# A change to a kernel

A Trainium2 kernel in raw Bass. Each change is traced through the code before it is run; then its result is given, and at the end why.

## The inputs

From the reference program:

~~~python
D_MODEL = 1024
BATCH = 1
SEQ = 256
DEPTH = 2
CHUNK = 64
N_MIXERS = 2
N_POOL_LAYERS = (DEPTH + 1) // 2
N_ATTN_LAYERS = DEPTH // 2
RMS_EPS = 1e-6
POOL_WINDOWS = (2, 4, 8, 16)
POOL_GROUPS = len(POOL_WINDOWS)
POOL_GW = D_MODEL // POOL_GROUPS
N_HEADS = 8
HEAD_DIM = 64
D_ATTN = N_HEADS * 2 * HEAD_DIM
Q_BLOCK = 128
ATTN_SCALE = HEAD_DIM ** -0.5
SUBLN_EPS = 1e-5
NEG_INF = -1e30
N_GROUPS = 4
EXPERTS_PER_GROUP = 8
N_EXPERTS = N_GROUPS * EXPERTS_PER_GROUP
TOP_K = 2
D_EXPERT = 512
DISPATCH_BLOCK = 256
kernel_name = "hybrid_pool_diffattn_hiermoe"
_drawn_inputs = setup_inputs
def setup_inputs(seed: int = 0) -> dict:
    key = jax.random.key(seed)
    ks = jax.random.split(key, 24)
    f32 = jnp.float32
    D = D_MODEL
    def nrm(k, shape, scale):
        return jax.random.normal(k, shape, f32) * scale
    return {
        "x": nrm(ks[0], (BATCH, SEQ, D), 1.0),
        "norm_mix_g": 1.0 + nrm(ks[1], (DEPTH, D), 0.02),
        "norm_ffn_g": 1.0 + nrm(ks[2], (DEPTH, D), 0.02),
        "pool_w": nrm(ks[3], (N_POOL_LAYERS, POOL_GROUPS, POOL_GW, POOL_GW), POOL_GW ** -0.5),
        "pool_scale": 1.0 + nrm(ks[4], (N_POOL_LAYERS, D), 0.02),
        "attn_wq": nrm(ks[5], (N_ATTN_LAYERS, D, D_ATTN), D ** -0.5),
        "attn_wk": nrm(ks[6], (N_ATTN_LAYERS, D, D_ATTN), D ** -0.5),
        "attn_wv": nrm(ks[7], (N_ATTN_LAYERS, D, D_ATTN), D ** -0.5),
        "attn_wo": nrm(ks[8], (N_ATTN_LAYERS, D_ATTN, D), D_ATTN ** -0.5),
        "attn_lq1": nrm(ks[9], (N_ATTN_LAYERS, HEAD_DIM), 0.1),
        "attn_lk1": nrm(ks[10], (N_ATTN_LAYERS, HEAD_DIM), 0.1),
        "attn_lq2": nrm(ks[11], (N_ATTN_LAYERS, HEAD_DIM), 0.1),
        "attn_lk2": nrm(ks[12], (N_ATTN_LAYERS, HEAD_DIM), 0.1),
        "attn_subln_g": 1.0 + nrm(ks[13], (N_ATTN_LAYERS, 2 * HEAD_DIM), 0.02),
        "moe_wg": nrm(ks[14], (DEPTH, D, N_GROUPS), D ** -0.5),
        "moe_bg": nrm(ks[15], (DEPTH, N_GROUPS), 0.01),
        "moe_we": nrm(ks[16], (DEPTH, D, N_EXPERTS), D ** -0.5),
        "moe_be": nrm(ks[17], (DEPTH, N_EXPERTS), 0.01),
        "moe_w1": nrm(ks[18], (DEPTH, N_EXPERTS, D, D_EXPERT), D ** -0.5),
        "moe_w3": nrm(ks[19], (DEPTH, N_EXPERTS, D, D_EXPERT), D ** -0.5),
        "moe_w2": nrm(ks[20], (DEPTH, N_EXPERTS, D_EXPERT, D), D_EXPERT ** -0.5),
        "final_g": 1.0 + nrm(ks[21], (D,), 0.02),
    }
def setup_inputs(seed=0):
    import zlib
    import numpy as np
    out = dict(_drawn_inputs(seed))
    spreads = {}
    factors = {'attn_lq1': 5.111,
     'attn_lk1': 8.0,
     'attn_subln_g': 10.373,
     'moe_bg': 9.282,
     'moe_be': 3.298,
     'final_g': 7.547,
     'attn_lq2': 8.0,
     'attn_lk2': 8.0}
    for name, (base, spread) in spreads.items():
        noise = np.random.default_rng([zlib.crc32(name.encode()), seed]).standard_normal(out[name].shape)
        drawn = base * np.exp(spread * noise) if base else spread * noise
        out[name] = __import__('jax').numpy.asarray(drawn.astype(out[name].dtype))
    for name, factor in factors.items():
        out[name] = (out[name] * factor).astype(out[name].dtype)
    return out
~~~

## The kernel

This version passes the check below. Parts that the changes do not touch are left out, as marked.

~~~python
import math
from contextlib import ExitStack
import numpy as np
import concourse.bass as bass
from concourse import mybir
F32 = mybir.dt.float32
I32 = mybir.dt.int32
ALU = mybir.AluOpType
ACT = mybir.ActivationFunctionType
AX = mybir.AxisListType.X
P = 128
S, D = 256, 1024
TH = S // P
KT = D // P
NH, HD = 8, 64
NG, EPG = 4, 8
NE = NG * EPG
F = 512
JT = F // P
SB = 32
NB = 2
CAP = SB * NB
PASSES = S // CAP
E4 = P // SB
# ... lines 25 to 31 stand in the diff
RING = 8
CH = 4096
CPE = 3
ACH = 8
WINDOWS = (2, 4, 8, 16)
RMS_EPS, SUB_EPS = 1e-6, 1e-5
BIG = 1024.0
PEN = 1e30
LAM_INIT = 0.8 - 0.6 * math.exp(-0.3)
LW = P + S
NR = NG + NE
assert GPB % 2 == 0 and NGRP % 2 == 0
assert (CPE * NE) % RING == 0 and ACH % RING == 0 and (CPE * BODY) % RING == 0
C_ID, C_U, C_ONE, C_DIST = 0, P, 2 * P, 3 * P
C_IOTA = C_DIST + LW
C_PLACE = C_IOTA + CAP
C_GROUP = C_PLACE + NE
C_BAND = C_GROUP + NE
# ... lines 50 to 59 left out
    for half, at, keys in ((0, 0, P), (1, P, S)):
# ... lines 61 to 69 left out
        at = C_BAND + g * BW
# ... lines 71 to 73 left out
def build(nc, x, norm_mix_g, norm_ffn_g, pool_w, pool_scale, wq, wk, wv, wo, lq1, lk1, lq2, lk2, subln_g,
          moe_wg, moe_bg, moe_we, moe_be, moe_w1, moe_w3, moe_w2, final_g, consts, out):
    with ExitStack() as ctx:
        def sb(name, shape, dt=F32):
            return ctx.enter_context(nc.sbuf_tensor(name, shape, dt))
        def sem(name):
            return ctx.enter_context(nc.semaphore(name))
        ring = sb("ring", [P, RING, CH])
# ... lines 82 to 84 left out
        late = sb("late", [P, 2048])
        spare = sb("spare", [P, CH])
        gain = late[:, 0:D]
        gcol = sb("gcol", [P, 3, KT])
        rrow = late[:, D:D + 2 * S].rearrange("p (a s) -> p a s", a=2)
# ... lines 90 to 94 left out
        lam4 = late[:, 1536:1536 + 4 * HD].rearrange("p (a d) -> p a d", a=4)
        subg = late[:, 1792:1792 + 2 * HD]
# ... lines 97 to 100 left out
        cnt = sb("cnt", [P, NE + NGRP + 2], I32)
# ... lines 102 to 125 left out
        sg = work[:, 4608:5632].rearrange("p (m b f) -> p m b f", m=4, b=NB)
# ... lines 127 to 135 left out
        ps = ctx.enter_context(nc.psum_tensor("ps", [P, 8, 512], F32))
# ... lines 137 to 141 left out
        LOGITS, RANKS = (5, 7), (6, 5)
        gu_ps = ps[:, 5, :].rearrange("p (b m f) -> p b m f", b=NB, m=2)
        gt_ps = ps[:, 4, :].rearrange("p (b s) -> p b s", b=NB)
        y_ps = ps[:, 6, :].rearrange("p (b n) -> p b n", b=NB)
        gt4_ps = ps[:, 7, :].rearrange("p (b s) -> p b s", b=NB)
        loaded = [sem(f"loaded{i}") for i in range(RING)]
        s_w = sem("s_w")
        s_x = [sem("s_x0"), sem("s_x1")]
        s_c, s_band, s_pw, s_wraw, s_rb, s_lam = (sem(n) for n in ("s_c", "s_band", "s_pw", "s_wraw", "s_rb", "s_lam"))
        s_rows = sem("s_rows")
        s_bc, s_bcc = sem("s_bc"), sem("s_bcc")
        s_wr = sem("s_wr")
        gain_in, gcol_in = sem("gain_in"), sem("gcol_in")
        s_diag, s_rr = sem("s_diag"), sem("s_rr")
        s_out = sem("s_out")
        s_aside = sem("s_aside")
        s_g4, s_gt4, s_gtc4 = sem("s_g4"), sem("s_gt4"), sem("s_gtc4")
        s_wave, s_go, s_xa = sem("s_wave"), sem("s_go"), sem("s_xa")
# ... lines 160 to 165 stand in the diff
        s_h = sem("s_h")
        s_r = sem("s_r")
        s_hn = sem("s_hn")
        s_mix, s_po = sem("s_mix"), sem("s_po")
        s_mixT = [sem("s_mixT_v"), sem("s_mixT_a")]
        s_tr = sem("s_tr")
        s_hT = [sem("s_hT_v"), sem("s_hT_a")]
        s_lg, s_A, s_rk, s_route = sem("s_lg"), sem("s_A"), sem("s_rk"), sem("s_route")
        s_count, s_place0 = sem("s_count"), sem("s_place0")
        s_dg, s_eg = sem("s_dg"), sem("s_eg")
        s_v = sem("s_v")
        s_a = sem("s_a")
        s_z = sem("s_z")
        s_vp = sem("s_vp")
        s_vs = [sem("s_vs_v"), sem("s_vs_a")]
        s_q, s_qc = sem("s_q"), sem("s_qc")
        s_k = sem("s_k")
        s_S, s_L, s_ex, s_p = sem("s_S"), sem("s_L"), sem("s_ex"), sem("s_p")
# ... lines 184 to 188 left out
        STEPS = ("onehot", "gated", "xg", "xgc", "gu", "exp", "den", "sig", "gh", "act", "actT", "y", "yc_v", "yc_a",
# ... lines 190 to 196 left out
        def use_before(layer):
            return layer * (CPE * NE + ACH) // RING
        def chunk_parts(layer, e, j):
            if j < 2:
                return (moe_w1, moe_w3)[j][layer, e, :, :].rearrange("(p k) n -> p (k n)", k=KT)
            return moe_w2[layer, e, :, :].rearrange("(p j) n -> p (j n)", j=JT)
        EARLY_C, ASIDE_C = RING + CPE - 1, CPE - 1
        SPARE_C, FILL_C, LATE_C = 2 * CPE - 1, RING + 2 * CPE - 1, 3 * CPE - 1
        LAST_C = CPE * (NE - 1)
        def swapped(e):
            return (CPE * e) % RING == RING - 1
# ... lines 208 to 216 left out
        def _(sp):
            def load(slot, src, signal):
                dst = ring[:, slot, :]
                if len(src.shape) == 3:
                    dst = dst.rearrange("p (k n) -> p k n", k=src.shape[1])
                sp.dma_start(dst, src).then_inc(signal, 16)
            def load_half(layer, c, half, signal):
                cols = slice(2048 * half, 2048 * half + 2048)
                sp.dma_start(ring[:, c % RING, cols], chunk_parts(layer, c // CPE, c % CPE)[:, cols]).then_inc(signal, 16)
            def row(dst, src):
                return sp.dma_start(dst, src.to_broadcast([P] + list(src.shape[1:])))
            for r, g in enumerate((norm_mix_g[0:1, :], pool_scale[0:1, :])):
                sp.dma_start(rows[32 * r:32 * r + 1, :], g).then_inc(s_rows, 16)
            for t in range(TH):
                sp.dma_start(x_sb[:, t, :], x[0, t * P:(t + 1) * P, :]).then_inc(s_x[t], 16)
            sp.dma_start(band, consts[:, C_BAND:C_ALL]).then_inc(s_band, 16)
            sp.dma_start(pw, pool_w[0].rearrange("g (c p) d -> p g c d", p=P)).then_inc(s_pw, 16)
            sp.dma_start(cst[:, :], consts[:, 0:C_BAND]).then_inc(s_c, 16)
            for i, g in enumerate((norm_mix_g[1, :], norm_ffn_g[0, :], norm_ffn_g[1, :])):
                sp.dma_start(gcol[:, i, :], g.rearrange("(p k) -> p k", k=KT)).then_inc(gcol_in, 16)
            sp.dma_start(wg_raw, moe_wg.rearrange("l (p k) n -> p l (k n)", k=KT)).then_inc(s_wraw, 16)
            sp.dma_start(we_raw, moe_we.rearrange("l (p k) n -> p l (k n)", k=KT)).then_inc(s_wraw, 16)
            for layer in range(2):
                row(rb[:, layer, 0:NG], moe_bg[layer:layer + 1, :]).then_inc(s_rb, 16)
                row(rb[:, layer, NG:NR], moe_be[layer:layer + 1, :]).then_inc(s_rb, 16)
            used = (main["gu"], main["gu"], main["y"])
            w2_aside = chunk_parts(1, 0, CPE - 1)
            attn_used = ((s_vp, 2), (s_vp, 2), (s_q, NH), (s_q, NH), (s_q, NH), (s_q, NH), (s_wo, 4), (s_wo, 4))
            for layer in range(2):
                if layer == 1:
                    sp.dma_start(spare[:, :], chunk_parts(1, 1, CPE - 1)).then_inc(s_spare, 16)
                for slot in range(RING):
                    if layer == 1 and slot == RING - 2:
# ... lines 250 to 256 stand in the diff
                    load(slot, chunk_parts(layer, c // CPE, c % CPE), loaded[slot])
                if layer == 1:
                    sp.wait_ge(s_lg, 4)
                    sp.dma_start(aside[0], w2_aside[:, 0:2048]).then_inc(s_aside, 16)
                steady = CPE * BODY
                def stream(it, c):
                    e, j = divmod(c - RING, CPE)
                    sp.wait_ge(used[j], it * BODY + (layer * NE + e + 1))
# ... lines 265 to 271 stand in the diff
                        load_half(layer, c, 0, s_first)
                        sp.wait_ge(used[(c + 1 - RING) % CPE], layer * NE + (c + 1 - RING) // CPE + 1)
                        load_half(layer, c + 1, 0, s_first)
                        for j in range(2):
                            load_half(layer, c + j, 1, loaded[(c + j) % RING])
                        sp.wait_ge(used[(c + 2 - RING) % CPE], layer * NE + (c + 2 - RING) // CPE + 1)
                        load_half(layer, c + 2, 0, s_fill)
                        load_half(layer, c + 2, 1, loaded[(c + 2) % RING])
                    elif c < LAST_C and (layer == 0 or c not in (EARLY_C, FILL_C)):
                        stream(ITERS - 1, c)
                if layer == 1:
                    row(gain[:, :], final_g.rearrange("(a d) -> a d", a=1)).then_inc(gain_in, 16)
                fb = more[layer]
                sp.wait_ge(s_route, layer + 1)
                most = sp.value_load(cnt[0:1, NE + NGRP:NE + NGRP + 1], min_val=0, max_val=S)
                with sp.If(most > CAP):
                    sp.wait_ge(main["y"], NE * (layer + 1))
                    with sp.Fori(0, PASSES - 1) as m:
                        with sp.If(most > CAP * m + CAP):
                            with sp.Fori(0, NE) as e:
                                n = m * NE + e
                                for j in range(CPE):
                                    load(j, chunk_parts(layer, e, j), fb[f"wl{j}"])
                                sp.wait_ge(fb["y"], n + 1)
                                sp.sem_inc(fb["passed"], 1)
                if layer == 0:
                    for c in range(ACH):
                        e, j = divmod(CPE * NE - RING + c, CPE)
                        sp.wait_ge(used[j], e + 1)
                        load(c, attn_parts(c), loaded[c])
# ... lines 302 to 304 left out
            for t in range(TH):
                for i in range(2):
                    sp.wait_ge(s_h, 2 + 2 * t + i + 1)
                    cols = slice(512 * i, 512 * (i + 1))
                    sp.dma_start(out[0, t * P:(t + 1) * P, cols], h_sb[:, t, cols]).then_inc(s_out, 16)
            sp.wait_ge(s_out, 64)
# ... lines 311 to 317 left out
        def _(pe):
# ... lines 319 to 327 left out
            def keep_clock(products, bank):
                for _ in range(products):
                    pe.matmul(ps[:, bank, :], zero, cst[:, 0:512], start=True, stop=True)
# ... lines 331 to 364 left out
            def first_blocks(layer, t):
# ... lines 366 to 368 left out
                else:
                    pe.wait_ge(main["onehot"], layer * (NGRP + 1) + 1)
# ... lines 371 to 378 left out
            def other_blocks(layer):
                pe.wait_ge(s_route, layer + 1)
                most = pe.value_load(cnt[0:1, NE:NE + 1], min_val=0, max_val=S)
                with pe.If(most > SB):
                    pe.wait_ge(main["xgc"], (layer * (NGRP + 1) + 1) * E4)
# ... lines 384 to 386 left out
            def group(s, g, u, placed, rounds, fullest, tokens, chunk, gates_of, first=False, last=None, short=False):
# ... lines 388 to 395 left out
                def expert(k):
                    n1 = g * E4 + k + 1
                    count = None if short else tokens(k)
                    by_halves = last is not None and k == E4 - 1
                    if by_halves:
                        pe.wait_ge(s_first, 32 * (last + 1))
                        lo, hi = sorted((LAST_C % RING, (LAST_C + 1) % RING))
                    else:
                        lo, hi = sorted((chunk(k, 0), chunk(k, 1)))
                    w = ring[:, lo:hi + 1:hi - lo, :].rearrange("p m (k n) -> p m k n", k=KT)
                    def gate_up(b, kts):
                        for kt in kts:
                            if k == 0 and b == 0 and kt % KPR == 0:
                                pe.wait_ge(s["xgc"], rounds + (kt // KPR + 1 - E4))
                            for j in range(JT):
                                mm = pe.matmul(gu_ps[SB * j:SB * (j + 1), b, :, :], xg[:, u, kt, b, k, :],
                                               w[:, :, kt, P * j:P * (j + 1)], start=(kt == 0 and b == 0),
                                               stop=(kt == KT - 1), skip_group_check=True)
# ... lines 414 to 423 stand in the diff
                        pe.wait_ge(s["onehot"], placed + 1)
                    else:
                        pe.wait_ge(s["xgc"], rounds + k)
                    if k == 2 and last is None:
                        pe.wait_ge(s["gtc"], gates_of)
                    gather(s["xg"], 1 - u, k)
                    if last is not None:
                        pe.wait_ge(s_g4, last * E4 + k + 1)
                        for b in range(1 if short else NB):
                            for t in range(TH):
                                mm = pe.transpose(gt4_ps[:, b, t * P:(t + 1) * P],
                                                  gated4[:, t, b, :, :].rearrange("p i s -> p (i s)"), ident)
                        mm.then_inc(s_gt4, 1)
                    elif k == E4 - 1:
                        keep_clock(FILL_LAST, 7)
                    if k == 1 and last is None:
                        pe.wait_ge(s["gated"], gates_of)
                        pe.wait_ge(s["xgc"], rounds + k + 1)
# ... lines 442 to 446 left out
                    pe.wait_ge(s["actT"], n1)
                    if k > 0:
                        for half in ("yc_v", "yc_a"):
                            pe.wait_ge(s[half], n1 - 1)
# ... lines 451 to 458 left out
                    def outputs(w):
                        down(w, 0, range(0, 2))
                        if by_halves:
                            chunk(k, 2)
                        down(w, 0, range(2, 3))
                        second_block(count, lambda: down(w, 1, range(0, 4)))
                        down(w, 0, range(3, 4)).then_inc(s["y"], 1)
                    def from_ring():
                        if by_halves:
                            pe.wait_ge(s_fill, 16 * (last + 1))
                            slot = (LAST_C + 2) % RING
                        else:
                            slot = chunk(k, 2)
                        outputs((ring[:, slot, 0:2048], ring[:, slot, 2048:4096]))
                    if first and k == 0:
                        pe.wait_ge(s_aside, 32)
                        outputs(aside)
                    elif first and k == 1:
                        pe.wait_ge(s_spare, 16)
# ... lines 478 to 484 stand in the diff
                        scatter_one(k, n1, count)
                        if k < TH:
                            for i in range(2):
                                pe.matmul(acc[:, k, i, :], ident, x_sb[:, k, 512 * i:512 * (i + 1)], start=False, stop=False,
                                          skip_group_check=True)
                    if k == E4 - 2:
                        keep_clock(FILL_NEXT, 7)
                    if k == E4 - 1 and last is None:
                        keep_clock(FILL_LAST, 7)
                def wave(b, swap):
                    for i in range(4):
                        r, t = slice(SB * i, SB * (i + 1)), (i + swap) % 2
                        mm = pe.matmul(acc[:, t, i // 2, 256 * (i % 2):256 * (i % 2 + 1)], gateT[r, b, t * P:(t + 1) * P],
                                       y4[r, b, :], start=False, stop=False, skip_group_check=True)
                    return mm
                def scatter_one(k, n1, count):
                    pe.wait_ge(s_gtc4, last * E4 + k + 1)
                    pe.wait_ge(s["yc_v"], n1)
                    if short:
                        pe.sem_inc(s_wave1, 2)
                    else:
                        with pe.If(count > SB):
                            pe.wait_ge(s["yc_a"], n1)
# ... lines 508 to 528 left out
                most = None if short else fullest()
# ... lines 530 to 533 left out
                elif most is None:
                    scatter(NB)
                else:
                    with pe.If(most > SB):
                        scatter(NB)
                    with pe.Else():
                        scatter(1)
            def experts(layer):
                u0 = use_before(layer)
                other_blocks(layer)
                def one_group(gg, short):
                    g = layer * NGRP + gg
                    def fullest():
                        return pe.value_load(cnt[0:1, NE + gg:NE + gg + 1], min_val=0, max_val=S)
                    def tokens(k):
                        e = gg * E4 + k
                        return pe.value_load(cnt[0:1, e:e + 1], min_val=0, max_val=S)
                    def chunk(k, j):
# ... lines 552 to 569 stand in the diff
                with pe.Fori(0, PASSES - 1) as m:
                    with pe.If(most > CAP * m + CAP):
                        first_gather(fb, m * (NGRP + 1) + 1)
                        with pe.Fori(0, NGRP // 2) as pair:
                            for u in range(2):
                                g = m * NGRP + pair * 2 + u
                                def chunk(k, j, g=g):
                                    pe.wait_ge(fb[f"wl{j}"], (g * E4 + (k + 1)) * 16)
                                    return j
                                placed = m * (NGRP + 1) + pair * 2 + (u + 1)
                                group(fb, g, u, placed, placed * E4, lambda: None, lambda k: None, chunk, g + 1)
            pe.wait_ge(s_z, 1)
            pe.wait_ge(s_rows, 32)
            broadcast(0, 4)
            broadcast(1, 6)
            pe.wait_ge(s_h, 2)
            pe.wait_ge(s_band, 16)
            for m in range(KT):
# ... lines 588 to 617 left out
            def second_layer():
                transposes(1, 0)
                u = CPE * NE // RING + 1
                def matrix(c, kt):
                    return ring[:, c + kt // 4, :].rearrange("p (k n) -> p k n", k=4)[:, kt % 4, :]
                for t in range(TH):
                    wait_hT(1, t)
                    for kt in range(KT):
                        if t == 0 and kt % 4 == 0:
                            pe.wait_ge(loaded[kt // 4], 16 * u)
# ... lines 628 to 637 left out
                def queries_keys(h):
# ... lines 639 to 642 left out
                    for i in range(2):
                        for kt in range(KT):
                            if h == 0 and kt % 4 == 0:
                                pe.wait_ge(loaded[2 + 2 * i + kt // 4], 16 * u)
# ... lines 647 to 684 left out
                def project(t, heads):
                    for h in heads:
                        if h % 4 == 0:
                            pe.wait_ge(loaded[6 + h // 4], 16 * u)
# ... lines 689 to 705 left out
                    if 4 <= h:
                        turn_output(h - 4)
                    if h == NH:
                        project(0, range(2, 4))
                    if h == NH + 1:
                        project(0, range(4, 5))
                        pe.wait_ge(s_L, 2 * NH)
                        project(1, range(0, 1))
                    if h == NH + 2:
                        project(0, range(5, 6))
                        project(1, range(1, 2))
                project(1, range(2, 3))
                project(0, range(6, NH))
                project(1, range(3, 4))
                transposes(2, 0)
                project(1, range(4, 5))
                logits_of(1, 2, 0)
                project(1, range(5, NH - 1))
# ... lines 724 to 731 stand in the diff
                experts(1)
                most = pe.value_load(cnt[0:1, NE + NGRP:NE + NGRP + 1], min_val=0, max_val=S)
                with pe.If(most > CAP):
                    passes(1, most)
            most = pe.value_load(cnt[0:1, NE + NGRP:NE + NGRP + 1], min_val=0, max_val=S)
            with pe.If(most < CAP + 1):
                second_layer()
            with pe.Else():
                passes(0, most)
                second_layer()
        @block.scalar
        def _(act_e):
            chain = [0]
            def norm(count, t, squares=None):
                squares = h_sb[:, t, :] if squares is None else squares
                tokens = x_sb[:, t, :]
                if count == 0:
                    act_e.wait_ge(s_x[t], 16)
                elif count == 4:
# ... lines 751 to 778 left out
            def first_blocks_gathered(layer):
                for r in range(E4):
                    act_e.wait_ge(main["xg"], layer * (NGRP + 1) * E4 + r + 1)
                    with_gain(layer, 0, r, EARLY[r], slice(0, P)).then_inc(main["xgc"], 1)
                act_e.wait_ge(s_route, layer + 1)
                most = act_e.value_load(cnt[0:1, NE:NE + 1], min_val=0, max_val=S)
                with act_e.If(most > SB):
# ... lines 786 to 788 left out
            def group(s, layer, g, u, rounds, gates, gates_of, last=False):
                for k in range(E4):
                    n1 = g * E4 + (k + 1)
                    act_e.wait_ge(s["gu"], n1)
                    act_e.activation(sg[:, 0, :, :], gu_ps[:, :, gates(k), :], ACT.Exp, scale=-1.0).then_inc(s["exp"], 1)
# ... lines 794 to 801 left out
                    act_e.wait_ge(s["y"], n1)
# ... lines 803 to 806 left out
            def experts(layer):
                first_blocks_gathered(layer)
                with act_e.Fori(0, ITERS) as it:
                    for gg in range(GPB):
                        group(main, layer, it * GPB + (layer * NGRP + gg), gg % 2,
                              it * (GPB * E4) + (layer * (NGRP + 1) + gg + 1) * E4,
                              lambda k, gg=gg: int(swapped(gg * E4 + k)), layer * (NGRP - 1) + gg + 1, gg == NGRP - 1)
                fb = more[layer]
                most = act_e.value_load(cnt[0:1, NE + NGRP:NE + NGRP + 1], min_val=0, max_val=S)
                with act_e.If(most > CAP):
                    with act_e.Fori(0, PASSES - 1) as m:
                        with act_e.If(most > CAP * m + CAP):
                            first_gathered(fb, layer, m * ((NGRP + 1) * E4))
                            with act_e.Fori(0, NGRP // 2) as pair:
                                for u in range(2):
                                    group(fb, layer, m * NGRP + pair * 2 + u, u, (m * (NGRP + 1) + pair * 2 + (u + 1)) * E4, lambda k: 0, m * NGRP + pair * 2 + (u + 1))
# ... lines 823 to 909 left out
        def _(ve):
            chain = [0]
            def then(ins):
                chain[0] += 1
                ins.then_inc(s_v, 1)
                ve.wait_ge(s_v, chain[0])
            def newton(root, mean, factor):
                if root.shape[1] == 1:
                    then(ve.scalar_tensor_tensor(factor, root, mean, root, ALU.mult, ALU.mult))
                else:
                    then(ve.tensor_tensor(factor, root, root, ALU.mult))
                    then(ve.tensor_tensor(factor, factor, mean, ALU.mult))
                then(ve.scalar_tensor_tensor(root, factor, 1.5, root, ALU.add, ALU.mult))
            def root(count, t):
                one = slice(t, t + 1)
                ve.wait_ge(s_ssq, 2 * count + t + 1)
                then(ve.tensor_scalar(mean_x[:, one], ssq[:, one], -0.5 / D, -0.5 * RMS_EPS, ALU.mult, ALU.add))
                ve.wait_ge(s_root, 2 * count + t + 1)
                newton(root_x[:, one], mean_x[:, one], newt_x[:, one])
            def norm(count, t, g):
                root(count, t)
                ve.scalar_tensor_tensor(h_sb[:, t, :], x_sb[:, t, :], root_x[:, t:t + 1], g, ALU.mult, ALU.mult).then_inc(s_h, 1)
            def copy_hT(number, t, first=1):
                ve.wait_ge(s_tr, 4 * number + 2 * t + 2)
                for i in range(first, 2):
                    ins = ve.tensor_tensor(hT[:, 4 * i:4 * i + 4, t * P:(t + 1) * P],
                                           ps[:, 2 * t + i, :].rearrange("p (k s) -> p k s", k=4),
                                           hT_gain(number)[:, 4 * i:4 * i + 4].unsqueeze(2).to_broadcast([P, 4, P]), ALU.mult)
# ... lines 938 to 941 left out
            def sm(at, *shape):
                n = int(np.prod(shape))
                v = small[:, at:at + n]
                return v if len(shape) == 1 else v.rearrange("p (a b) -> p a b", a=shape[0])
            def wide(v, n):
                return v.unsqueeze(2).to_broadcast([P, v.shape[1], n])
            def first_max(vals, n, top, hit, index):
                then(ve.tensor_reduce(top, vals, AX, ALU.max))
                then(ve.scalar_tensor_tensor(hit, vals, top, places[:, 0:n], ALU.is_ge, ALU.mult))
                then(ve.tensor_reduce(index, hit, AX, ALU.min))
            def choose(layer, t):
                L, hit, M = sm(192, TH, NR)[:, t], sm(264, TH, NE)[:, t], sm(328, TH, NE)[:, t]
                one = slice(t, t + 1)
                gtop, gidx = sm(392, TH)[:, one], sm(394, TH)[:, one]
                dg, d2 = sm(408, TH, NG)[:, t], sm(418, TH)[:, one]
                v1, v2, idx1, idx2 = (sm(at, TH)[:, one] for at in (480, 482, 484, 496))
                one1, one2 = sm(512, TH, NE)[:, t], sm(576, TH, NE)[:, t]
# ... lines 959 to 961 left out
                then(ve.scalar_tensor_tensor(L, ps[:, LOGITS[t], 0:NR], root_x[:, one], rb[:, layer, :], ALU.mult, ALU.add))
                first_max(L[:, 0:NG], NG, gtop, hit[:, 0:NG], gidx)
                then(ve.tensor_scalar(M, group_of, gidx, -PEN, ALU.not_equal, ALU.mult))
# ... lines 965 to 969 left out
                then(ve.tensor_scalar(one1, places, idx1, None, ALU.is_equal))
                then(ve.scalar_tensor_tensor(M, one1, -3 * PEN, M, ALU.mult, ALU.add))
                first_max(M, NE, v2, hit, idx2)
                ve.scalar_tensor_tensor(A[:, t, :], places, idx2, one1, ALU.is_equal, ALU.add).then_inc(s_A, 1)
                ins = ve.tensor_tensor(d2, v2, v1, ALU.subtract)
                if t == TH - 1:
                    ins.then_inc(s_dg, 1)
                then(ve.tensor_scalar(one2, places, idx2, None, ALU.is_equal))
            def rank(layer, t):
                ve.wait_ge(s_rk, 2 * layer + t + 1)
                then(ve.scalar_tensor_tensor(R[:, t, 0:NE], ps[:, RANKS[t], 0:NE], 1.0, A[:, t, :], ALU.add, ALU.mult))
                place_block(t, 0, 0, 0).then_inc(main["onehot"] if t == TH - 1 else s_place0, 1)
            def count_tokens(layer):
                for t in range(TH):
                    ins = place_block(t, 0, 0, 1)
                counts, most = sm(640, NE), sm(640 + NE, NGRP)
                ve.wait_ge(s_count, layer + 1)
# ... lines 987 to 993 stand in the diff
                eg, e2 = sm(400, TH, NG), sm(416, TH)
                gs, den, w1, w2 = sm(486, TH), sm(490, TH), sm(492, TH), sm(494, TH)
                one1, one2 = sm(512, TH, NE), sm(576, TH, NE)
                ve.wait_ge(s_eg, 2 * layer + 1)
                then(ve.tensor_reduce(gs, eg, AX, ALU.add))
                ve.wait_ge(s_eg, 2 * layer + 2)
                then(ve.tensor_scalar(den, e2, 1.0, None, ALU.add))
                then(ve.tensor_tensor(den, den, gs, ALU.mult))
                then(ve.reciprocal(w1, den))
                then(ve.tensor_tensor(w2, w1, e2, ALU.mult))
                then(ve.tensor_tensor(one1, one1, wide(w1, NE), ALU.mult))
                then(ve.tensor_tensor(one2, one2, wide(w2, NE), ALU.mult))
                then(ve.tensor_tensor(W[:, :, :], one1, one2, ALU.add))
            def place_block(t, gl, u, b):
                return ve.tensor_tensor(onehot[:, u, t, b, :, :],
                                        iota[:, SB * b:SB * (b + 1)].unsqueeze(1).to_broadcast([P, E4, SB]),
                                        R[:, t, E4 * gl:E4 * (gl + 1)].unsqueeze(2).to_broadcast([P, E4, SB]), ALU.is_equal)
            def place(s, gl, u):
                for t in range(TH):
                    ins = ve.tensor_tensor(onehot[:, u, t, :, :, :],
                                           iota.rearrange("p (b s) -> p b s", b=NB).unsqueeze(2).to_broadcast([P, NB, E4, SB]),
                                           R[:, t, bass.ds(gl * E4, E4)].unsqueeze(1).unsqueeze(3).to_broadcast([P, NB, E4, SB]),
                                           ALU.is_equal)
# ... lines 1017 to 1030 stand in the diff
                                       act[:, i, :].rearrange("p (i q) -> p q i", q=JT))
                ins.then_inc(s["actT"], 1)
            def group(s, g, gl, u, placed, tokens, gates, last=None):
                ve.wait_ge(s["xg"], placed * E4)
                place(s, gl + 1, 1 - u)
                ve.wait_ge(s["onehot"], placed)
                for t in range(0 if last is not None else TH):
                    ins = ve.tensor_tensor(gated[:, t, :, :, :], onehot[:, u, t, :, :, :],
                                           W[:, t, bass.ds(gl * E4, E4)].unsqueeze(1).unsqueeze(3).to_broadcast([P, NB, E4, SB]),
                                           ALU.mult)
                if last is None:
                    ins.then_inc(s["gated"], 1)
                for k in range(E4):
                    n1 = g * E4 + (k + 1)
                    if last is not None:
                        for t in range(TH):
                            ins = ve.tensor_tensor(gated4[:, t, :, :, :],
                                                   onehot[:, u, t, :, k, :].unsqueeze(2).to_broadcast([P, NB, 4, SB]),
                                                   W[:, t, bass.ds(gl * E4 + k, 1)].unsqueeze(1).unsqueeze(3)
                                                   .to_broadcast([P, NB, 4, SB]), ALU.mult)
                        ins.then_inc(s_g4, 1)
                    count = tokens(k)
                    if count is None:
                        gate_rows(s, n1, NB, gates(k))
                    else:
                        with ve.If(count > SB):
                            gate_rows(s, n1, NB, gates(k))
                        with ve.Else():
                            gate_rows(s, n1, 1, gates(k))
                    ve.wait_ge(s["y"], n1)
# ... lines 1061 to 1068 left out
            def experts(layer):
                gates(layer)
                ve.wait_ge(main["xgc"], (layer * (NGRP + 1) + 1) * E4)
                then(ve.memset(ps[:, 0:4, :], 0.0))
                with ve.Fori(0, ITERS) as it:
                    for gg in range(GPB):
                        def tokens(k, gg=gg):
                            return ve.value_load(cnt[0:1, bass.ds(it * BODY + (gg * E4 + k), 1)], min_val=0, max_val=S)
                        group(main, it * GPB + (layer * NGRP + gg), it * GPB + gg, gg % 2,
                              it * GPB + (layer * (NGRP + 1) + gg + 1), tokens,
                              lambda k, gg=gg: int(swapped(gg * E4 + k)),
                              layer if gg == NGRP - 1 else None)
                fb = more[layer]
                most = ve.value_load(cnt[0:1, NE + NGRP:NE + NGRP + 1], min_val=0, max_val=S)
                with ve.If(most > CAP):
                    with ve.Fori(0, PASSES - 1) as m:
                        with ve.If(most > CAP * m + CAP):
# ... lines 1086 to 1088 left out
                            with ve.Fori(0, NGRP // 2) as pair:
                                for u in range(2):
                                    g = pair * 2 + u
                                    group(fb, m * NGRP + g, g, u, m * (NGRP + 1) + g + 1, lambda k: None, lambda k: 0)
                                    ve.wait_ge(fb["sc"], ACC * (m * NGRP + g + 1))
# ... lines 1094 to 1116 left out
            for t in range(TH):
                ve.wait_ge(s_po, t + 1)
                then(ve.tensor_tensor(h_sb[:, t, :], gain[:, :], ps[:, 4 + 2 * t:6 + 2 * t, :].rearrange("p a b -> p (a b)"),
                                      ALU.mult))
# ... lines 1121 to 1136 left out
            for t in range(TH):
                copy_hT(1, t)
                token_factor(2, t)
                ins = ve.tensor_scalar(diag[:, t, :], ident, root_x[:, t:t + 1], None, ALU.mult)
            ins.then_inc(s_diag, 1)
            for t in range(TH):
                ve.wait_ge(s_vp, t + 1)
                ve.tensor_scalar(v_sb[:, t, 512:1024], ps[:, 2 * t + 1, :], root_x[:, t:t + 1], None, ALU.mult)\
                  .then_inc(s_vs[0], 1)
            ve.wait_ge(s_rr, 1)
            then(ve.tensor_scalar(rrow[:, 0, :], ps[:, 4, 0:S], HD ** -0.5, None, ALU.mult))
            then(ve.tensor_copy(rrow[:, 1, :], ps[:, 4, 0:S]))
            ve.wait_ge(s_lam, 80)
            for i in range(2):
                then(ve.tensor_tensor(small[:, 700:764], lam4[:, 2 * i, :], lam4[:, 2 * i + 1, :], ALU.mult))
                then(ve.tensor_reduce(small[:, 432 + i:433 + i], small[:, 700:764], AX, ALU.add))
# ... lines 1153 to 1157 left out
            then(ve.tensor_scalar(subg[:, :], subg[:, :], 1.0 - LAM_INIT, None, ALU.mult))
            def copy_queries_keys(h):
                ve.wait_ge(s_q, h + 1)
                ve.tensor_tensor(qk[:, :, h, :], ps[:, h % 2, :].rearrange("p (m s) -> p m s", m=2), rrow[:, :, :], ALU.mult)\
                  .then_inc(s_qc, 1)
            def logits(h):
                ve.wait_ge(s_S, h + 1)
                for c in range(2):
                    ve.scalar_tensor_tensor(prob[:, h % 2, c, :], dist, -(2.0 ** (-8.0 * (h + 1) / NH)),
                                            ps[:, 2 + c, 0:LW], ALU.mult, ALU.add).then_inc(s_L, 1)
                ve.wait_ge(s_L, 2 * (h + 1))
                for c in range(2):
                    for t, cols in ((0, slice(0, P)), (1, slice(P, LW))):
                        at = 440 + 8 * (h % 2) + 2 * c + t
                        ve.tensor_reduce(small[:, at:at + 1], prob[:, h % 2, c, cols], AX, ALU.max, negate=True)\
                          .then_inc(s_m, 1)
            def weights(h):
# ... lines 1175 to 1178 left out
                then(ve.tensor_scalar(r[:, 2:4], r[:, 2:4], lam, None, ALU.mult))
                for t, cols in ((0, slice(0, P)), (1, slice(P, LW))):
                    ins = ve.tensor_scalar(prob[:, h % 2, 1, cols], prob[:, h % 2, 1, cols], r[:, 2 + t:3 + t], None, ALU.mult)
                then(ins)
                ve.scalar_tensor_tensor(kT[:, h, 0:P], prob[:, h % 2, 0, 0:P], r[:, 0:1], prob[:, h % 2, 1, 0:P],
                                        ALU.mult, ALU.subtract)
                then(ve.scalar_tensor_tensor(qT[:, h, :], prob[:, h % 2, 0, P:LW], r[:, 1:2], prob[:, h % 2, 1, P:LW],
                                             ALU.mult, ALU.subtract))
                ve.sem_inc(s_p, 1)
            def normalise(h):
                ve.wait_ge(s_osq, h + 1)
                then(ve.tensor_scalar(mean_o, small[:, 460:462], -0.5 / (2 * HD), -0.5 * SUB_EPS, ALU.mult, ALU.add))
                ve.wait_ge(s_oroot, h + 1)
                newton(small[:, 464:466], mean_o, newt_o)
                for t in range(TH):
                    ins = ve.scalar_tensor_tensor(h_sb[:, t, h * P:(h + 1) * P], ps[:, 5 + h % 2, t * P:(t + 1) * P],
                                                  small[:, 464 + t:465 + t], subg[:, :], ALU.mult, ALU.mult)
# ... lines 1196 to 1215 left out
            for t in range(TH):
                root(4, t)
                for i in range(2):
                    cols = slice(512 * i, 512 * (i + 1))
                    ve.scalar_tensor_tensor(h_sb[:, t, cols], acc[:, t, i, :], root_x[:, t:t + 1], gain[:, cols],
                                            ALU.mult, ALU.mult).then_inc(s_h, 1)
# ... lines 1222 to 1237 left out
~~~

## The check

Each version is built for the chip and then run in the instruction-level simulator with its race detector on. The run must end, and the outputs must be finite and agree with the reference within bounds. A version can fail by a data race, a semaphore race, a deadlock, NaN or inf, wrong values, a read of memory that it has not written, or a refusal by the build. The simulator fills memory that was never written with NaN and refuses most reads of bytes that still belong to an earlier tile. The race detector takes semaphore waits and drains, with what follows from them, as order. Queue order serves between TensorE's matmuls and transposes, except in the row-tile case below; on another engine it does not order a compute instruction's write after an earlier compute instruction's read, whatever the distance. It also counts as data races, when nothing orders them, two engines on one PSUM bank and 32-partition quadrant, reads included; two matmuls from different row tiles of one tiling mode into one bank and quadrant; and two Pool instructions in which different Q7 cores both read or both write the same 16 partitions, the cores being counted from each operand's start partition. A wait on an engine's compute instruction covers its earlier compute instructions. Most reads of SBUF or PSUM bytes last written under another tensor's name are refused, padding included.

## Change 1, to the kernel above

~~~diff
--- before.py
+++ after.py
@@ -25,7 +25,7 @@
 GPB = 8
 BODY = GPB * E4
 ITERS = NE // BODY
-LONG = 2
+LONG = (2, 4)
 KPR = KT // E4
 NGRP = NE // E4
 ACC = 4
@@ -160,6 +160,7 @@
         s_wave1 = sem("s_wave1")
         s_spare, s_late = sem("s_spare"), sem("s_late")
         s_first, s_fill = sem("s_first"), sem("s_fill")
+        s_half, s_early = sem("s_half"), sem("s_early")
         s_ssq = sem("s_ssq")
         s_root = sem("s_root")
         s_x2 = sem("s_x2")
@@ -250,7 +251,7 @@
                         sp.wait_ge(s_o, NH)
                         sp.dma_start(aside[1], w2_aside[:, 2048:4096]).then_inc(s_aside, 16)
                         sp.wait_ge(s_os, NH)
-                        sp.dma_start(late[:, :], chunk_parts(1, 2, CPE - 1)[:, 0:2048]).then_inc(s_late, 16)
+                        sp.dma_start(late[:, :], chunk_parts(1, 2, CPE - 1)[:, 2048:4096]).then_inc(s_late, 16)
                     if layer == 1:
                         sp.wait_ge(*attn_used[slot])
                     c = slot + RING if layer == 1 and slot in (ASIDE_C, SPARE_C) else slot
@@ -265,7 +266,11 @@
                     load(c % RING, chunk_parts(layer, it * BODY + c // CPE, c % CPE), loaded[c % RING])
                 for c in range(RING, steady):
                     if layer == 1 and c == LATE_C:
-                        sp.wait_ge(used[0], NE + 1)
+                        sp.wait_ge(s_half, 1)
+                        load_half(1, c, 0, loaded[c % RING])
+                        load_half(1, c + 1, 0, s_early)
+                    elif layer == 1 and c == LATE_C + 1:
+                        sp.wait_ge(used[1], NE + 1)
                         load_half(1, c, 1, loaded[c % RING])
                     elif c == LAST_C:
                         sp.wait_ge(used[(c - RING) % CPE], layer * NE + (c - RING) // CPE + 1)
@@ -414,10 +419,12 @@
                         return mm
                     gate_up(0, range(0, 4))
                     second_block(count, lambda: gate_up(1, range(0, 4)))
+                    if first and k == 0:
+                        gate_up(0, range(4, 5)).then_inc(s_half, 1)
                     if by_halves:
                         for j in range(2):
                             chunk(k, j)
-                    gate_up(0, range(4, 7))
+                    gate_up(0, range(5 if first and k == 0 else 4, 7))
                     second_block(count, lambda: gate_up(1, range(4, 8)))
                     gate_up(0, range(7, 8)).then_inc(s["gu"], 1)
                     if k == 0:
@@ -478,7 +485,7 @@
                         outputs((spare[:, 0:2048], spare[:, 2048:4096]))
                     elif first and k == 2:
                         pe.wait_ge(s_late, 16)
-                        outputs((late, ring[:, chunk(k, 2), 2048:4096]))
+                        outputs((ring[:, chunk(k, 2), 0:2048], late))
                     else:
                         from_ring()
                     if last is not None:
@@ -552,18 +559,20 @@
                         c = CPE * (gg * E4 + k) + j
                         ahead = 1 if layer == 1 and c % RING in (ASIDE_C, SPARE_C) else 0
                         pe.wait_ge(loaded[c % RING], (u0 + c // RING + 1 - ahead) * 16)
+                        if layer == 1 and c == LATE_C + 1:
+                            pe.wait_ge(s_early, 16)
                         return c % RING
                     done = layer * (NGRP + 1) + gg + 1
                     group(main, g, gg % 2, done, done * E4, fullest, tokens, chunk, layer * (NGRP - 1) + gg + 1,
                           layer == 1 and gg == 0, layer if gg == NGRP - 1 else None, short)
-                for gg in range(LONG):
+                for gg in range(LONG[layer]):
                     one_group(gg, False)
                 most = pe.value_load(cnt[0:1, NE + NGRP + 1:NE + NGRP + 2], min_val=0, max_val=S)
                 with pe.If(most > SB):
-                    for gg in range(LONG, NGRP):
+                    for gg in range(LONG[layer], NGRP):
                         one_group(gg, False)
                 with pe.Else():
-                    for gg in range(LONG, NGRP):
+                    for gg in range(LONG[layer], NGRP):
                         one_group(gg, True)
             def passes(layer, most):
                 fb = more[layer]
@@ -724,8 +733,10 @@
                 ranks(1, 0)
                 project(1, range(NH - 1, NH))
                 transposes(2, 1)
+                keep_clock(1, 4)
                 logits_of(1, 2, 1)
                 first_blocks(1, 0)
+                keep_clock(1, 4)
                 ranks(1, 1)
                 token_counts()
                 first_blocks(1, 1)
@@ -987,7 +998,7 @@
                 then(ve.tensor_copy(counts, ps[:, RANKS[0], 0:NE]))
                 then(ve.tensor_reduce(most, counts.rearrange("p (g e) -> p g e", g=NGRP), AX, ALU.max))
                 then(ve.tensor_reduce(sm(640 + NE + NGRP, 1), most, AX, ALU.max))
-                then(ve.tensor_reduce(sm(640 + NE + NGRP + 1, 1), most[:, LONG:NGRP], AX, ALU.max))
+                then(ve.tensor_reduce(sm(640 + NE + NGRP + 1, 1), most[:, LONG[layer]:NGRP], AX, ALU.max))
                 then(ve.tensor_copy(cnt[:, :], sm(640, NE + NGRP + 2)))
                 ve.sem_inc(s_route, 1)
             def gates(layer):
@@ -1017,14 +1028,15 @@
                 ins.then_inc(s["onehot"], 1)
             def gate_rows(s, n1, blocks, m):
                 b = slice(0, blocks)
+                ve.wait_ge(s["gu"], n1)
+                ve.tensor_tensor(sg[:, 3, b, :], gu_ps[:, b, m, :], gu_ps[:, b, 1 - m, :], ALU.mult).then_inc(s["gh"], 1)
                 ve.wait_ge(s["exp"], n1)
                 ve.tensor_scalar(sg[:, 1, b, :], sg[:, 0, b, :], 1.0, None, ALU.add).then_inc(s["den"], 1)
                 ve.wait_ge(s["den"], n1)
                 ve.reciprocal(sg[:, 2, b, :], sg[:, 1, b, :]).then_inc(s["sig"], 1)
                 ve.wait_ge(s["sig"], n1)
-                ve.tensor_tensor(sg[:, 3, b, :], sg[:, 2, b, :], gu_ps[:, b, m, :], ALU.mult).then_inc(s["gh"], 1)
                 ve.wait_ge(s["gh"], n1)
-                ve.tensor_tensor(act[:, b, :], sg[:, 3, b, :], gu_ps[:, b, 1 - m, :], ALU.mult).then_inc(s["act"], 1)
+                ve.tensor_tensor(act[:, b, :], sg[:, 2, b, :], sg[:, 3, b, :], ALU.mult).then_inc(s["act"], 1)
                 ve.wait_ge(s["act"], n1)
                 for i in range(blocks):
                     ins = ve.transpose(actT[:, i, :].rearrange("p (q s) -> p q s", q=JT),
~~~

### Trace

1. The diff, in order:
 - `LONG` becomes a tuple (2, 4), indexed by layer in four places.
 - New semaphores `s_half` and `s_early`.
 - `late` is loaded with columns 2048:4096 of expert 2's w2 in layer 1, instead of 0:2048.
 - The `stream` loop: at LATE_C, ring slot 0 half 0 and slot 1 half 0 are loaded after `s_half`; at LATE_C + 1, slot 1 half 1 is loaded.
 - `gate_up` is split at kt 4 for the first expert, with `s_half` raised.
 - `outputs` for k == 2 takes `(ring half 0, late)`.
 - `chunk` gets a wait on `s_early`.
 - Two `keep_clock(1, 4)` calls write PSUM bank 4.
 - The `most[:, LONG[layer]:NGRP]` reduce.
 - `gate_rows`: the product of the two halves of `gu_ps` (bank 5) comes first, after a wait on `s["gu"]`; the final product then reads only `sg`.

2. `LONG`. NGRP = 32 / 4 = 8. Layer 0 runs groups 0-1 long and 2-7 by `cnt[NE + NGRP + 1]`; layer 1 runs 0-3 long and 4-7 by the same cell. `count_tokens(layer)` reduces `most[:, LONG[layer]:NGRP]`, so 6 or 4 values. Writer and reader use the same index, so a short group is taken only when its own maximum is at most SB. The parameter `layer` exists in both functions. Consistent.

3. Chunk numbers: RING = 8 and CPE = 3, so LATE_C = 8, which is expert 2's j = 2 (w2) in slot 0. LATE_C + 1 = 9 is expert 3's j = 0 (w1) in slot 1. Layer 1's expert 0 uses c = 0 and 1, in slots 0 and 1. Half 0 is columns 0:2048, and with n = 512 that is kt 0 to 3.

4. Can half 0 of slots 0 and 1 be overwritten while still being read? PE issues `gate_up(0, range(0, 4))`, then `second_block(... gate_up(1, range(0, 4)))`, then `gate_up(0, range(4, 5)).then_inc(s_half, 1)`. The Trainium skill's TensorE page states that MATMULs start and complete in program order, so the increment from kt 4 follows every kt 0-3 read of both blocks. SP's `sp.wait_ge(s_half, 1)` precedes both half loads. `first` holds only for layer 1 and gg 0, and `k == 0` selects one expert, so the semaphore reaches exactly 1. The remaining calls cover kt 5-6, then 7: none is lost or repeated.

5. Half 1 of slot 1: `sp.wait_ge(used[1], NE + 1)` is main["gu"] at 33, raised by layer 1's expert 0 after kt 7; block 1's kt 4-7 are issued before that last matmul. The overwrite is ordered.

6. Semaphore totals. For c = 8, `loaded[0]` gains 16, as it did when half 1 was loaded. For c = 9, `loaded[1]` gains 16 from half 1 and `s_early` 16 from half 0. Expert 3's `chunk(3, 0)` computes c = 9 and waits on `loaded[1]` and then on `s_early` 16. No two DMAs in flight fill one count here. Does SP's wait on `s_half` deadlock? Expert 0 of layer 1 needs slots 0 and 1, both loaded by the earlier slot loop, so PE reaches kt 4 without chunk 8. No cycle arises.

7. Expert 2's w2: the ring holds columns 0:2048 in slot 0, `late` holds 2048:4096, and `outputs((ring[:, chunk(k, 2), 0:2048], late))` has that order. `chunk(2, 2)` waits on `loaded[0]`, and the `s_late` wait stays. The `late` DMA keeps its destination and its waits on `s_o` and `s_os`; only the source columns move. Half 1 of slot 0 is not read by expert 2. That closes the split.

8. `keep_clock(1, 4)` writes bank 4 from `zero` and `cst`. The bank is `gt_ps` in the expert stage; whether `project`, `turn_output` or `first_blocks` leaves live data there in second_layer lies in lines left out. No verdict is taken from it.

9. `gate_rows` before: `ve.wait_ge(s["exp"], n1)` stood ahead of both reads of `gu_ps`. ScalarE raises `exp` on `act_e.activation(sg[:, 0, :, :], gu_ps[:, :, gates(k), :], ACT.Exp, scale=-1.0)`, so VectorE began reading bank 5 only after ScalarE had finished with it.

10. `gate_rows` after: `ve.wait_ge(s["gu"], n1)` and then `tensor_tensor(sg[:, 3, b, :], gu_ps[:, b, m, :], gu_ps[:, b, 1 - m, :], ...)`. ScalarE's only printed wait before its Exp is also `act_e.wait_ge(s["gu"], n1)`. For layer 0's first expert, n1 = 1: PE raises `gu` to 1, and both engines are released by the same increment. Does any other wait hold one back? VectorE's earlier lines in the group wait on `xg` and `onehot`, and ScalarE's on nothing between `gu` and Exp. The wait on `exp` now stands after VectorE's product, and ScalarE waits for nothing that product raises before its Exp. A middle expert, n1 = 17, has the same form.

11. Footprint: `gu_ps = ps[:, 5, :]` is all in bank 5 on partitions 0-127, and `[P, NB, 2, 128]` puts blocks and both m in that one bank. ScalarE reads bank 5 in all four quadrants, as does VectorE. The Trainium skill's PSUM page says that two engines in one bank and quadrant at once collide, reads included, ScalarE with VectorE among the measured pairs. The check counts such a pair as a data race when nothing orders it, and step 10 found no order.

12. The same instruction has both tensor inputs in PSUM. The skill's PSUM page says that VectorE takes at most one, and that the second is then read as zeros without an error. On that basis `sg[:, 3]` would be zero and every expert's output lost. Whether the builder refuses such operands is not shown in the code.

13. The rest of `gate_rows`: `sg[:, 3]` is written under `gh`, which is waited on before `act`; `sig` is waited on as well; both inputs of the last product are in SBUF. The previous expert's read of `sg[:, 3]` was waited on through `act`. These orders hold.

14. Ranking: the weight-half rearrangement closes in steps 4 to 7. The unordered ScalarE and VectorE reads of bank 5 occur for the first expert of layer 0 on every schedule, and the detector works from order, not timing. The two PSUM inputs would lead to wrong values or possibly a refusal, but the printed lines and the skill describe no error at build. The forecast is a data race on PSUM bank 5, with refusal by the build as the main alternative.

Verdict before the run: it fails with a data race (chance of passing: 4 in 100).

### Result

The version was refused by the build.

~~~text
AssertionError: tensor_tensor: in0 and in1 cannot both be in PSUM; an instruction reads at most one non-scalar input from PSUM (copy one to SBUF first)
  line 1145, in _: experts(0)
  line 1089, in experts: group(main, it * GPB + (layer * NGRP + gg), it * GPB + gg, gg % 2,
  line 1069, in group: gate_rows(s, n1, NB, gates(k))
  line 1032, in gate_rows: ve.tensor_tensor(sg[:, 3, b, :], gu_ps[:, b, m, :], gu_ps[:, b, 1 - m, :], ALU.mult).then_inc(s["gh"], 1)
~~~

## Trying a fix

Step 12 found it: `in0` and `in1` in the message are `gu_ps[:, b, m, :]` and `gu_ps[:, b, 1 - m, :]`, both PSUM. The repair must stage one in SBUF, after `exp` because of steps 10 and 11, and keep the product independent of `sig`.

~~~diff
--- before.py
+++ after.py
@@ -1029,10 +1029,10 @@
             def gate_rows(s, n1, blocks, m):
                 b = slice(0, blocks)
-                ve.wait_ge(s["gu"], n1)
-                ve.tensor_tensor(sg[:, 3, b, :], gu_ps[:, b, m, :], gu_ps[:, b, 1 - m, :], ALU.mult).then_inc(s["gh"], 1)
                 ve.wait_ge(s["exp"], n1)
+                ve.tensor_copy(sg[:, 3, b, :], gu_ps[:, b, m, :])
                 ve.tensor_scalar(sg[:, 1, b, :], sg[:, 0, b, :], 1.0, None, ALU.add).then_inc(s["den"], 1)
                 ve.wait_ge(s["den"], n1)
                 ve.reciprocal(sg[:, 2, b, :], sg[:, 1, b, :]).then_inc(s["sig"], 1)
+                ve.tensor_tensor(sg[:, 3, b, :], sg[:, 3, b, :], gu_ps[:, b, 1 - m, :], ALU.mult).then_inc(s["gh"], 1)
                 ve.wait_ge(s["sig"], n1)
                 ve.wait_ge(s["gh"], n1)
~~~

The product now has one PSUM input. The wait on `den` covers the earlier copy into `sg[:, 3]`, and the wait on `exp` puts both VectorE reads of bank 5 after ScalarE's Exp. `gh` and `sig` still rise once per expert, and no space is added. The main risk is a fault the build refusal hid: `keep_clock(1, 4)` may meet a live bank 4 in left-out lines. The half loads appear ordered, so a pass is likelier. Chance of passing: 83 in 100.

The patched version passed the check.

The run confirms the patch as a whole, though not on a chip: the build accepts each product with one PSUM input, and the simulated run ends without a race. It cures the fault. It gives up the product ahead of the wait on `exp`, and with it the overlap with ScalarE's Exp, and adds a `tensor_copy` per call. The final product still reads only `sg`. The forecast's risk at bank 4 guessed at left-out lines; no fault showed there.

## Why change 1 failed

The deciding rule is that a VectorE instruction takes at most one tensor input from PSUM. The Trainium skill's PSUM page states it, and the build enforces it when the instruction is created, so no simulation follows and the race detector never sees this version.

Before the change, `sg[:, 2, b, :]` or `sg[:, 3, b, :]` in SBUF was the other input of each product that read `gu_ps`, and the wait on `exp` kept both reads behind ScalarE's.

On a chip. The build refuses this version, so no program exists and nothing reaches a chip.

The trace in hindsight. Step 12 found the very instruction and the rule, and then left it: "Whether the builder refuses such operands is not shown in the code." Step 14 ranked it below the race, and its sentence "The forecast is a data race on PSUM bank 5, with refusal by the build as the main alternative" put the two in the wrong order.

The forecast took it as likelier that a breach of the one-PSUM-input limit would get past the build, although the check lists a refusal by the build as a way to fail and each version is built before it is simulated.

The race of steps 9 to 11 was not run. On the printed lines `gu` releases both engines, so the suspicion is reasonable. The patched version does not have it: `ve.wait_ge(s["exp"], n1)` again precedes VectorE's reads of bank 5. Steps 4 to 7, on the half loads, hold.

To carry over. When a change reorders VectorE arithmetic on matmul results, check the memory of both tensor inputs of each new instruction. Two PSUM inputs to one `tensor_tensor` are refused at build, ahead of any race the same reordering may open.
